# A change to a kernel

A Trainium2 kernel in Tile. Each change is traced through the code before it is run; then its result is given, and at the end why.

## The inputs

From the reference program:

~~~python
D_MODEL = 1024
BATCH = 1
SEQ = 1024
DEPTH = 1
DEC_BATCH = 1
DEC_SEQ = 64
PAST_LEN = 512
CHUNK = 64
Q_BLOCK = 128
NORM_EPS = 1e-6
SSM_D_INNER = 2 * D_MODEL
SSM_HEAD_DIM = 64
SSM_HEADS = SSM_D_INNER // SSM_HEAD_DIM
SSM_GROUPS = 4
SSM_HEADS_PER_GROUP = SSM_HEADS // SSM_GROUPS
SSM_D_STATE = 128
SSM_CONV = 4
SSM_CONV_DIM = SSM_D_INNER + 2 * SSM_GROUPS * SSM_D_STATE
DT_MIN = 1e-3
DT_MAX = 1e-1
ATT_HEADS = 8
ATT_HEAD_DIM = 64
ATT_QK_WIDTH = 2 * ATT_HEADS * ATT_HEAD_DIM
ATT_V_WIDTH = ATT_HEADS * 2 * ATT_HEAD_DIM
ROPE_THETA = 500000.0
ROT_DIM = ATT_HEAD_DIM // 4
D_FF = 2816
FFN_CONV = 3
IN_SIZES = (SSM_D_INNER, SSM_CONV_DIM, SSM_HEADS, ATT_QK_WIDTH, ATT_QK_WIDTH, ATT_V_WIDTH, D_MODEL, D_MODEL)
IN_WIDTH = sum(IN_SIZES)
kernel_name = "hybrid_ssd_diffattn_convffn_stream_step"
~~~

The reference program's inputs, by name, type and shape:

~~~text
x_prompt: float32 [1, 1024, 1024]
x_sample: float32 [1, 64, 1024]
cache_k: float32 [1, 1, 512, 16, 64]
cache_v: float32 [1, 1, 512, 8, 128]
state_ssm: float32 [1, 1, 32, 64, 128]
state_ssm_conv: float32 [1, 1, 3, 3072]
state_ffn_conv: float32 [1, 1, 2, 2816]
norm_mix_w: float32 [1, 1024]
w_in: float32 [1, 1024, 10272]
ssm_conv_w: float32 [1, 4, 3072]
ssm_conv_b: float32 [1, 3072]
ssm_dt_bias: float32 [1, 32]
ssm_a_log: float32 [1, 32]
ssm_d: float32 [1, 32]
ssm_norm_w: float32 [1, 2048]
q_norm_w: float32 [1, 64]
k_norm_w: float32 [1, 64]
lambda_q1: float32 [1, 64]
lambda_k1: float32 [1, 64]
lambda_q2: float32 [1, 64]
lambda_k2: float32 [1, 64]
subln_w: float32 [1, 128]
w_branch_ssm: float32 [1, 2048, 1024]
w_branch_attn: float32 [1, 1024, 1024]
w_out: float32 [1, 1024, 1024]
norm_ffn_w: float32 [1, 1024]
w_up: float32 [1, 1024, 5632]
ffn_conv_w: float32 [1, 3, 2816]
ffn_conv_b: float32 [1, 2816]
w_down: float32 [1, 2816, 1024]
~~~

## The kernel

This version passes the check below. Parts that the changes do not touch are left out, as marked.

~~~python
import math
from itertools import chain
from contextlib import ExitStack
import concourse.bass as bass
import concourse.tile as tile
from concourse import mybir
from concourse._compat import with_exitstack
F32 = mybir.dt.float32
R32 = mybir.dt.float32r
AF = mybir.ActivationFunctionType
ALU = mybir.AluOpType
AX = mybir.AxisListType
PSUM = bass.MemoryType.PSUM
DRAM = bass.MemoryType.DRAM
P = 128
D = 1024
KT = D // P
TP, TS = 1024, 64
T = TP + TS
PAST = 512
WIDE = ((0, 384), (384, 384), (768, 320))
EPS = 1e-6
LAMBDA_INIT = 0.8 - 0.6 * math.exp(0.0)
NEG = -1.0e30
DFF = 2816
FT = DFF // P
NORM = (128, 256, 192, 192, 192, 128)
LN_EXP = "natural_log_exp_and_others"
DOWN = (8, 6, 8)
QW = T // 4
RW = 2 * QW + 4
ROWS = dict(fa=8, fb=8, fu=4, fs=2, fp=2, fh=2)
PARTS = ("b11", "t2", "b21", "t3", "t1", "t4", "b22")
FPADW = 2 + TP + 2 + TS
FCONVW = FPADW - 2
CONV_TILES = 24
B_Q, B_K, B_V, B_Z, B_X, B_G = 0, 8, 16, 20, 36, 60
WMAX = 4 * (256 + 16)
ATT_ORDER = (7, 0, 6, 1, 5, 2, 8, 4, 3)
BG = 8
TURNS = ((0, 1), (2,), (3,), (4,), (5,), (6, 7))
QR = 10
QSQ = 1
BF = 3
NXR = 4
NSQ = 3
QUICK = 400
AT = 4
AHEAD_IN = 100
AHEAD = 100
ZR = 3
LAST = 200
ATT_STEPS = 1.9
SCAN_STEPS = 1.5
BRANCH_AT = 4
def group(g):
    return 16 + g, 20 + g, *range(4 * g, 4 * g + 4)
ORDER = (("g", (15, 14)), ("z", range(4)), ("c", group(0)), ("g", range(13, 7, -1)), ("c", group(1)), ("c", group(2)),
         ("z", range(4, 8)), ("c", group(3)), ("z", range(8, 16)), ("g", range(7, 1, -1)))
O_MIX, O_FFN, O_CW, O_CB, O_SN, O_D = 0, 8, 16, 112, 136, 152
O_QN, O_KN, O_FW, O_FB, O_CS = 168, 176, 184, 250, 272
O_FS, O_DTB, O_AL, O_SUB, O_LAM = 344, 388, 420, 452, 580
N_PRM = 836
@with_exitstack
def hybrid_layer(ctx: ExitStack, tc: tile.TileContext, xT, prm, cst, rope, wvd, win, wbs, wba, wout, wup, wdn,
                 ckT, cv, st0, yT, kT, v, ssm, conv, ffn):
    nc = tc.nc
    V, S, G, PE = nc.vector, nc.scalar, nc.gpsimd, nc.tensor
    act = S.activation
    load = nc.sync.dma_start
    dram = ctx.enter_context(tc.tile_pool(name="dram", bufs=1, space=DRAM))
    cp = ctx.enter_context(tc.tile_pool(name="cp", bufs=1))
    def scratch(name, shape, dt=F32):
        return dram.tile(shape, dt, name=name, tag=name)
# ... lines 75 to 83 left out
    par = cp.tile([P, N_PRM], F32, name="par")
    con = cp.tile([P, 4 * P], F32, name="con")
    ident, ones, tri, blk = (con[:, i * P : (i + 1) * P] for i in range(4))
    eps_t = cp.tile([P, 1], F32, name="eps_t")
    V.memset(eps_t, EPS)
    def col(o):
        return par[:, o : o + 1]
    pm = ctx.enter_context(tc.tile_pool(name="pm", bufs=2, space=PSUM))
    more, at_bank = (None, 0), 0
    def acc(w):
        nonlocal at_bank
        pool, n = more
        at_bank = (at_bank + 1) % (n + 2)
        pool, tag = (pool, "mx") if at_bank < n else (pm, "mm")
        t = pool.tile([P, 512], F32, name=tag, tag=tag)
        return t[:, :w]
    wp = tc.alloc_tile_pool(name="wp", bufs=1, side="right")
    xn_pool = tc.alloc_tile_pool(name="xn", bufs=1, side="right")
    def rows_by_part(name):
        return [[xn_pool.tile([P, KT, w], R32, name=f"{name}_{u}{x}", tag=f"{u}{x}") for u in ("hi", "lo")]
                for x, (c, w) in enumerate(WIDE)]
    xn = rows_by_part("xn")
    extra, turn, ahead, quick = None, 0, AHEAD_IN, QUICK
    def weights(block, k, m, pool=None):
        nonlocal turn
        if pool is None:
            turn = (turn + 1) % 3
        p, b = (pool, 1) if pool is not None else (extra, 1) if extra is not None and turn == 0 else (wp, 2)
        w = p.tile([P, WMAX], F32, name="w_f", tag="w_f", bufs=b)
        hi = p.tile([P, WMAX], R32, name="w_hi", tag="w_hi", bufs=b)
        lo = p.tile([P, WMAX], R32, name="w_lo", tag="w_lo", bufs=b)
        w, hi, lo = (t[:, : k * m].rearrange("p (k m) -> p k m", k=k) for t in (w, hi, lo))
        with tc.high_priority(ahead):
            load(out=w, in_=block.rearrange("p (k m) -> p k m", k=k))
            S.copy(hi, w)
            V.tensor_tensor(out=lo, in0=w, in1=hi, op=ALU.subtract)
        return hi, lo
    def product(ps, terms):
        n = len(terms)
        for i, (a_hi, a_lo, b_hi, b_lo) in enumerate(terms):
            PE.matmul(ps, a_hi, b_hi, start=i == 0, stop=False)
            PE.matmul(ps, a_hi, b_lo, start=False, stop=False)
            PE.matmul(ps, a_lo, b_hi, start=False, stop=i == n - 1)
    def project(block, evac):
        w_hi, w_lo = weights(block, KT, P)
        for (c, w), (hi, lo) in zip(WIDE, xn):
            ps = acc(w)
            product(ps, [(w_hi[:, k], w_lo[:, k], hi[:, k], lo[:, k]) for k in range(KT)])
            with tc.high_priority(quick or ahead):
                evac(ps, c, w)
            yield
    def branch(stage, side, src, wts, gates, adds, out):
        parts = rows_by_part("b")
        for (c, w), (hi, lo) in zip(WIDE, parts):
            for k in range(8):
                if stage is None:
                    for u, t in enumerate((hi, lo)):
                        load(out=t[:, k].bitcast(F32), in_=src[D * u + P * k : D * u + P * (k + 1), c : c + w])
                else:
                    t = stage()[:, :w]
                    load(out=t, in_=src[P * k : P * (k + 1), c : c + w])
                    S.copy(hi[:, k], t)
                    V.tensor_tensor(out=lo[:, k], in0=t, in1=hi[:, k], op=ALU.subtract)
        for ms in TURNS:
            wt = [weights(wts[m], KT, P) for m in ms]
            for (c, w), (hi, lo) in zip(WIDE, parts):
                for m, (w_hi, w_lo) in zip(ms, wt):
                    beside = []
                    for d, r0 in ([(g_sc, gates)] if gates is not None else []) + [(d, 0) for d in adds]:
                        t = side()[:, :w]
                        load(out=t, in_=d[r0 + P * m : r0 + P * (m + 1), c : c + w])
                        beside.append(t)
                    to = beside[0] if beside else side()[:, :w]
                    ps = acc(w)
                    product(ps, [(w_hi[:, k], w_lo[:, k], hi[:, k], lo[:, k]) for k in range(KT)])
                    with tc.high_priority(ahead):
                        if not beside:
                            S.copy(to, ps)
                        elif not adds:
                            V.scalar_tensor_tensor(to, to, 1.0, ps, ALU.add, ALU.mult)
                        else:
                            V.tensor_tensor(out=beside[1], in0=beside[1], in1=ps, op=ALU.add)
                    if adds:
                        V.scalar_tensor_tensor(to, to, 1.0, beside[1], ALU.add, ALU.mult)
                        V.tensor_tensor(out=to, in0=to, in1=beside[2], op=ALU.add)
                    out(m, c, to)
                    yield
    def store(dst):
        return lambda m, c, t: load(out=dst[P * m : P * (m + 1), c : c + t.shape[1]], in_=t)
    def run(gen):
        for _ in gen:
            pass
    def rstd_of(pool, out, mean, w, tag, scale=1.0, top=384, t=None):
        t = t or [pool.tile([P, top], F32, name=f"{tag}{i}", tag=f"{tag}{i}") for i in range(2)]
        u, r = (x[: out.shape[0], :w] for x in t)
        act(u, mean, AF.Ln, bias=eps_t[: out.shape[0]], scale=scale)
        act(r, u, AF.Exp, scale=-0.5)
        act(u, r, AF.Square, scale=math.sqrt(0.5 * scale))
        V.scalar_tensor_tensor(u, mean, EPS / scale, u, ALU.add, ALU.mult)
        V.scalar_tensor_tensor(out, u, -1.5, r, ALU.add, ALU.mult)
    dq = tc.alloc_tile_pool(name="dq", bufs=1)
    nacum, decs = (dq.tile([P, 9, 32], F32, name=n) for n in ("nacum", "decs"))
    dtt = dq.tile([P, 2, 9, 32], F32, name="dtt")
    dt_tok, dtw = dtt[:, 0], dtt[:, 1]
    conv_o = dq.tile([P, CONV_TILES, 6], F32, name="conv_o")
    s1 = ExitStack()
    ps1 = s1.enter_context(tc.tile_pool(name="ps1", bufs=1, space=PSUM))
    more = s1.enter_context(tc.tile_pool(name="psx", bufs=3, space=PSUM)), 3
    def stat(w):
        t = ps1.tile([P, 512], F32, name="st", tag="st", bufs=3)
        return t[:, :w]
    st = tc.alloc_tile_pool(name="st", bufs=1, side="right")
    extra = tc.alloc_tile_pool(name="wx1", bufs=1, side="right")
    first = tc.alloc_tile_pool(name="wx0", bufs=1, side="right")
    with tc.tile_pool(name="nx", bufs=1) as nx:
        S.preload_act_table_set(LN_EXP)
        c = 0
        for x, w in enumerate(NORM):
            xc = nx.tile([P, KT, max(NORM)], F32, name="xc", tag="xc", bufs=3)
            ps = stat(w)
            for k in range(KT):
                load(out=xc[:, k, :w], in_=xT[:, k, c : c + w])
                if x == 0 and k == 3:
                    load(out=con, in_=cst)
            if x == 0:
# ... lines 209 to 211 left out
            for k in range(KT):
                sq = nx.tile([P, max(NORM)], F32, name="nsq", tag="nsq", bufs=NSQ)
                if k % 2:
                    (G if x else V).tensor_tensor(out=sq[:, :w], in0=xc[:, k, :w], in1=xc[:, k, :w], op=ALU.mult)
                else:
                    act(sq[:, :w], xc[:, k, :w], AF.Square)
                PE.matmul(ps, ones, sq[:, :w], start=k == 0, stop=k == KT - 1)
            rs = nx.tile([P, max(NORM)], F32, name="nrs", tag="nrs", bufs=2)
            rstd_of(nx, rs[:, :w], ps, w, "nn", 1.0 / D, max(NORM))
            for k in range(KT):
                xr = nx.tile([P, max(NORM)], F32, name="nxr", tag="nxr", bufs=NXR)
                (G if k % 3 == 2 else V).tensor_tensor(out=xr[:, :w], in0=xc[:, k, :w], in1=rs[:, :w], op=ALU.mult)
                hi, lo = (t[:, k, c % 384 : c % 384 + w] for t in xn[c // 384])
                act(hi, xr[:, :w], AF.Copy, scale=col(O_MIX + k))
                V.scalar_tensor_tensor(lo, xr[:, :w], col(O_MIX + k), hi, ALU.mult, ALU.subtract)
            c += w
    def staged(name):
        return st.tile([P, 384], F32, name=name, tag="zr", bufs=ZR)
    def values(f, dt=None, pools=(None, None)):
        m = 256 if dt is None else 272
        w2 = [weights(win[B_V + 2 * f - 4 + u] if dt is None else wvd[2 * f + u], 4, m, pools[u]) for u in range(2)]
        for i in range(9):
            n = min(P, T - i * P)
# ... lines 235 to 248 left out
    for _ in range(9):
# ... lines 250 to 253 left out
    with tc.tile_pool(name="qk", bufs=1) as qk:
        rp = qk.tile([P, 2, T], F32, name="rp")
        load(out=rp, in_=rope)
        wq8 = qk.tile([P, 8], F32, name="wq8")
        V.tensor_scalar_mul(wq8, par[:, O_QN : O_QN + 8], 0.125)
        def row(name, w=T):
            t = qk.tile([P, T], F32, name=name, tag="qr", bufs=QR)
            return t[:, :w]
        def split_out(src, j, n, to):
            hi = qk.tile([P, T], R32, name="qh", tag="qh", bufs=2)[:, :n]
            lo = qk.tile([P, T], R32, name="ql", tag="ql", bufs=2)[:, :n]
            S.copy(hi, src)
            V.tensor_tensor(out=lo, in0=src, in1=hi, op=ALU.subtract)
            for u, t in enumerate((hi, lo)):
                load(out=to[D * u + P * j : D * u + P * (j + 1), :], in_=t.bitcast(F32))
        def heads(blk0, wcol, to, plain):
            ss = row("ss")
            rows = [row("qr") for _ in range(KT)]
            def block(j):
                r = rows[j]
                def evac(ps, c, w):
                    S.copy(r[:, c : c + w], ps)
                    if j == 0:
                        act(ss[:, c : c + w], ps, AF.Square)
                    else:
                        sq = qk.tile([P, 384], F32, name="qsq", tag="qsq", bufs=QSQ)
                        act(sq[:, :w], ps, AF.Square)
                        V.tensor_tensor(out=ss[:, c : c + w], in0=ss[:, c : c + w], in1=sq[:, :w], op=ALU.add)
                return project(win[blk0 + j], evac)
            tiles = [block(j) for j in range(KT)]
            run(chain(*tiles))
            rs = qk.tile([P, T], F32, name="qrs", tag="qrs")
# ... lines 286 to 289 left out
            def finish(j):
                if plain is not None:
                    load(out=plain[P * j : P * (j + 1), :], in_=rows[j])
                split_out(rows[j], j, T, to)
# ... lines 294 to 298 left out
            for c in (0, T // 2):
                cs = slice(c, c + T // 2)
                t1 = qk.tile([P, T // 2], F32, name="t1", tag="t1")
                t2 = qk.tile([P, T // 2], F32, name="t2", tag="t2")
# ... lines 303 to 311 left out
        def steps():
            small = lambda n: qk.tile([P, 9, 32], F32, name=n, tag=n)
# ... lines 314 to 327 left out
            an = qk.tile([P, 32], F32, name="an")
# ... lines 329 to 359 left out
    more = None, 0
# ... lines 361 to 363 left out
    cv_pool = tc.alloc_tile_pool(name="cv", bufs=1, side="right")
    def gate_tiles(tiles):
        for j in tiles:
            def evac(ps, c, w):
                gt = staged("gt")[:, :w]
                act(gt, ps, AF.Tanh, scale=0.5)
                load(out=g_sc[P * j : P * (j + 1), c : c + w], in_=gt)
            yield from project(win[B_G + j], evac)
    def z_tiles(tiles):
        for j in tiles:
            def evac(ps, c, w):
                zr = staged("zr")[:, :w]
                act(zr, ps, AF.Tanh, scale=0.5)
                V.scalar_tensor_tensor(zr, zr, 1.0, ps, ALU.add, ALU.mult)
                load(out=z_sc[P * j : P * (j + 1), c : c + w], in_=zr)
            yield from project(win[B_Z + j], evac)
    def conv_tiles(tiles):
        for f in tiles:
            tail = None
            def evac(ps, c, w):
                nonlocal tail
                n = min(w, TP - c)
                pre = cv_pool.tile([P, 387], F32, name="pre", tag="pre", bufs=2)
                cc = cv_pool.tile([P, 384], F32, name="cc", tag="cc", bufs=3)
# ... lines 388 to 409 left out
    def stream():
        for kind, which in ORDER:
            yield from {"c": conv_tiles, "z": z_tiles, "g": gate_tiles}[kind](which)
        two = [gate_tiles([j]) for j in (1, 0)]
        for _ in WIDE:
            for u in two:
                yield next(u)
    filler, spare = stream(), 0.0
    def fill(rate):
        nonlocal spare
        spare += rate
        while spare >= 1:
            next(filler, None)
            spare -= 1
    with (tc.tile_pool(name="ak", bufs=1) as ak, tc.tile_pool(name="at", bufs=1) as at,
          tc.tile_pool(name="psc", bufs=1, space=PSUM) as psc, tc.tile_pool(name="psa", bufs=1, space=PSUM) as pa):
        def head_tiles(h):
            def fetch(name, n, b, parts):
                t = ak.tile([P, n], R32, name=name, tag=name, bufs=b)
                for lo, src in parts:
                    load(out=t[lo : lo + src.shape[0]].bitcast(F32), in_=src)
                return t
# ... lines 432 to 438 left out
            v_t = ak.tile([P, 9, P], F32, name="v_t", tag="v_t", bufs=2)
            load(out=v_t[:, :8], in_=v[0:TP, P * h : P * (h + 1)].rearrange("(a p) e -> p a e", p=P))
            load(out=v_t[:TS, 8], in_=v[TP:T, P * h : P * (h + 1)])
            cv_t = ak.tile([P, 4, P], F32, name="cv_t", tag="cv_t", bufs=1)
            load(out=cv_t, in_=cv[:, P * h : P * (h + 1)].rearrange("(a p) e -> p a e", p=P))
            return q_t, kh_t, kl_t, ch_t, cl_t, v_t, cv_t
        def attend(h, i, tiles, o_t, ssq, s0):
# ... lines 446 to 448 left out
            sm = at.tile([P, 2], F32, name="sm", tag="sm", bufs=3)
            mx = at.tile([P, 2], F32, name="mx", tag="mx", bufs=3)
            both = None
            sc = []
            for c in range(2):
                if nk <= 512:
                    if both is None:
                        both = psc.tile([P, 1024], F32, name="sc", tag="sc", bufs=2)
                    ps = both[:, 512 * c : 512 * c + 512]
                else:
                    ps = psc.tile([P, 1024], F32, name="sc", tag="sc", bufs=2)
# ... lines 460 to 480 left out
            for c in range(2):
                p_t = at.tile([P, 1024], F32, name="p_t", tag="p_t", bufs=4)
# ... lines 483 to 491 left out
            for b0 in range(0, nb, 4):
                pt = pa.tile([P, 512], F32, name="pt", tag="pt", bufs=2)
                a4 = at.tile([P, 512], F32, name="a_t", tag="a_t", bufs=AT)
# ... lines 495 to 508 left out
            po = pa.tile([P, 512], F32, name="po", tag="pt", bufs=2)
# ... lines 510 to 521 left out
        def head_out(h, o_t, ssq, s0):
            ms, rs, t0, t1 = (at.tile([P, 9], F32, name=n, tag=n, bufs=2) for n in ("ms", "ors", "on0", "on1"))
# ... lines 524 to 530 left out
            V.tensor_tensor(out=t1, in0=ms, in1=t0, op=ALU.mult)
            V.scalar_tensor_tensor(rs, t1, 1.5, t0, ALU.add, ALU.mult)
            for b0 in range(0, 9, 4):
                pt = pa.tile([P, 512], F32, name="pt2", tag="pt", bufs=2)
                top = min(9, b0 + 4)
                for i in range(b0, top):
                    n = min(P, T - i * P)
                    V.scalar_tensor_tensor(o_t[:n, i], o_t[:n, i], rs[:n, i : i + 1], wsub[:n], ALU.mult, ALU.mult)
                    PE.transpose(pt[:, (i - b0) * P : (i - b0) * P + n], o_t[:n, i], ident[:n, :n])
                w = min(T, top * P) - b0 * P
                hi, lo = (at.tile([P, 512], R32, name=n, tag="a_t", bufs=AT)[:, :w] for n in ("oh", "ol"))
                S.copy(hi, pt[:, :w])
                V.tensor_tensor(out=lo, in0=pt[:, :w], in1=hi, op=ALU.subtract)
                for u, t in enumerate((hi, lo)):
                    load(out=o_sc[D * u + P * h : D * u + P * (h + 1), b0 * P : b0 * P + w], in_=t.bitcast(F32))
        tiles = head_tiles(0)
        lam = at.tile([P, 4], F32, name="lam")
        lt = at.tile([P, 512], F32, name="lt", tag="a_t", bufs=AT)[:, :64]
        wsub = at.tile([P, P], F32, name="wsub")
# ... lines 550 to 555 left out
        nlam = at.tile([P, 1], F32, name="nlam")
        V.tensor_tensor(out=nlam, in0=lam[:, 1:2], in1=lam[:, 0:1], op=ALU.subtract)
        V.tensor_scalar_add(nlam, nlam, -LAMBDA_INIT)
        late = []
        for h in range(8):
            if h:
                tiles = head_tiles(h)
            o_t = at.tile([P, 9, P], F32, name="o_t", tag="o_t", bufs=2)
            ssq = at.tile([P, 9], F32, name="ssq", tag="ssq", bufs=2)
            s0 = at.tile([P, 9], F32, name="s0", tag="s0", bufs=2)
            V.memset(ssq, 1.0)
            V.memset(s0, 1.0)
            last = None
            for x, i in enumerate(ATT_ORDER):
                unit = attend(h, i, tiles, o_t, ssq, s0)
                next(unit)
                if last is not None:
                    run(last)
                last = unit
                for f in late:
                    f()
                late = []
                fill(ATT_STEPS)
            run(last)
            late = [lambda h=h, o=o_t, q=ssq, s=s0: head_out(h, o, q, s)]
        late[0]()
    with (tc.tile_pool(name="sin", bufs=1) as sin, tc.tile_pool(name="sp", bufs=1) as sp,
          tc.tile_pool(name="psi", bufs=1, space=PSUM) as psi, tc.tile_pool(name="pss", bufs=1, space=PSUM) as pss):
        more = psi, 1
        def fetch(g, c, w):
            t = sin.tile([P, 6, 384], F32, name="in", tag="in", bufs=2)
            z = sin.tile([P, 4, 384], F32, name="zin", tag="zin", bufs=2)[:, :, :w]
            four = slice(4 * P * g, 4 * P * (g + 1))
            for u in range(2):
                load(out=t[:, u, :w], in_=x_sc[P * (16 + 4 * u + g) : P * (17 + 4 * u + g), c : c + w])
            for d, src in ((t[:, 2:, :w], x_sc), (z, z_sc)):
                load(out=d, in_=src[four, c : c + w].rearrange("(j p) t -> p j t", p=P))
            return t[:, 0:2], t[:, 2:6], z
        def front(g, ch, o, bx, xs):
            L = P if ch < 8 else TS
            c0, cs = P * ch, slice(o, o + L)
            h8 = slice(8 * g, 8 * g + 8)
            bc = sin.tile([P, 8, P], F32, name="bc", tag="bc", bufs=4)
            load(out=bc[:, :, :L], in_=a_sc[h8, c0 : c0 + L].unsqueeze(0).to_broadcast([P, 8, L]))
            e2 = sp.tile([P, 4, P], F32, name="e2", tag="e2", bufs=3)
# ... lines 601 to 603 left out
            tr = psi.tile([P, 512], F32, name="tr", tag="tr")
            for j in range(4):
                PE.transpose(tr[:L, P * j : P * (j + 1)], xs[:, j, cs], ident)
            cb = psi.tile([P, 512], F32, name="cb", tag="cb")
            PE.transpose(cb[:L, 0:P], bx[:, 0, cs], ident)
            PE.matmul(cb[:L, P : P + L], bx[:, 0, cs], bx[:, 1, cs], start=True, stop=True)
            b_cb = sp.tile([P, 2 * P], F32, name="b_cb", tag="b_cb", bufs=3)
            S.copy(b_cb[:L, : P + L], cb[:L, : P + L])
            xx = sp.tile([P, 2, 8, 64], F32, name="xx", tag="xx", bufs=2)
# ... lines 613 to 620 left out
        def back(g, ch, bx, y, state, start, L, cs, bc, e2, b_cb, xdt, xw):
            h8 = slice(8 * g, 8 * g + 8)
            yi = psi.tile([P, 4, P], F32, name="yi", tag="yi")
# ... lines 624 to 628 left out
            if state is not None:
                ye = pss.tile([P, 4, P], F32, name="ye", tag="ye")
# ... lines 631 to 633 left out
                V.tensor_tensor(out=y[:, :, cs], in0=y[:, :, cs], in1=yi[:, :, :L], op=ALU.add)
            else:
                S.copy(y[:, :, cs], yi[:, :, :L])
            up = pss.tile([P, 512], F32, name="stp", tag="stp")
            PE.matmul(up, b_cb[:L, :P], xw[:L].rearrange("p e q -> p (e q)"), start=True, stop=True)
            new = sp.tile([P, 512], F32, name="state", tag="state", bufs=2)
            if state is None:
                S.copy(new, up)
            else:
                G.tensor_tensor(out=new.rearrange("p (e q) -> p e q", e=8), in0=state.rearrange("p (e q) -> p e q", e=8),
                                in1=decs[:, ch, h8].unsqueeze(2).to_broadcast([P, 8, 64]), op=ALU.mult)
# ... lines 645 to 648 left out
        def gated(g, c, w, xs, zt, y):
            for j in range(4):
                V.scalar_tensor_tensor(y[:, j], xs[:, j, :w], col(O_D + 4 * g + j), y[:, j], ALU.mult, ALU.add)
            G.tensor_tensor(out=y, in0=y, in1=zt, op=ALU.mult)
            act(zt, y, AF.Square)
            G.tensor_tensor(out=zt[:, 0:2], in0=zt[:, 0:2], in1=zt[:, 2:4], op=ALU.add)
            G.tensor_tensor(out=zt[:, 0], in0=zt[:, 0], in1=zt[:, 1], op=ALU.add)
        def normed(g, c, w, xs, zt, y):
            rows = slice(4 * P * g, 4 * P * (g + 1))
            part = lambda d: d[rows, c : c + w].rearrange("(j p) t -> p j t", p=P)
            ps = psi.tile([P, 512], F32, name="gst", tag="cb")[:, :w]
            PE.matmul(ps, ones, zt[:, 0], start=True, stop=True)
            rs = sp.tile([P, 384], F32, name="grs", tag="grs", bufs=2)[:, :w]
            with tc.high_priority(ahead):
                S.copy(rs, ps)
            rstd_of(sp, rs, rs, w, "gn", 0.25 / 512)
            for j in range(4):
                V.scalar_tensor_tensor(y[:, j], y[:, j], col(O_SN + 4 * g + j), rs, ALU.mult, ALU.mult)
            load(out=part(y_sc), in_=y)
        def scan():
            spans = [(g, c, w) for g in range(4) for c, w in WIDE]
            steps = [(i, g, c, w, o) for i, (g, c, w) in enumerate(spans) for o in range(0, w, P)]
            got, due = [fetch(*x) for x in spans[:2]], None
            def begin(i, g, c, w, o):
                return front(g, (c + o) // P, o, *got[i][:2])
            coming = begin(*steps[0])
            for n, (i, g, c, w, o) in enumerate(steps):
                now, coming = coming, begin(*steps[n + 1]) if n + 1 < len(steps) else None
                if c == 0 and o == 0:
                    state = None
                    start = sp.tile([P, 512], F32, name="start", tag="start")
                    load(out=start, in_=st0[:, 512 * g : 512 * (g + 1)])
                yield i
                bx, xs, zt = got[i]
                if o == 0:
                    y = sp.tile([P, 4, 384], F32, name="y", tag="y", bufs=2)
                state = back(g, (c + o) // P, bx, y, state, start, *now)
                if o == 1 * P and due is not None:
                    normed(*due)
                if c + o + P >= min(c + w, T):
# ... lines 689 to 692 left out
                    if i + 2 < len(spans):
                        got.append(fetch(*spans[i + 2]))
                    yield i
            with tc.high_priority(LAST):
                gated(*due)
                normed(*due)
            yield i
        def stage():
            return bs.tile([P, 384], F32, name="b_f", tag="b_f", bufs=BF)
        def side():
            return bs.tile([P, 384], F32, name="b_g", tag="b_g", bufs=BG)
        def branch_tiles():
            nonlocal bs
            cv_pool.release()
            st.release()
            bs = tc.alloc_tile_pool(name="bs", bufs=1, side="right")
            yield from branch(None, side, o_sc, wba, D, (), store(m_sc))
            yield from branch(stage, side, y_sc[:D], wbs[0], None, (), store(n_sc))
        bs, late = None, chain(filler, branch_tiles())
        for i in scan():
            if i == BRANCH_AT and late is not None:
                filler, late = late, None
            fill(SCAN_STEPS)
        load(out=conv, in_=conv_o)
        run(filler)
    more = None, 0
    dq.release()
    units = tc.alloc_tile_pool(name="un", bufs=1)
    def unit(pool, tag):
        return pool.tile([P, 4, QW], R32, name=tag, tag=tag)
    mix = [[[unit(units, f"m{q}{h}{x}") for x in range(2)] for h in range(2)] for q in range(4)]
    def mixed(m, c, t):
        w = t.shape[1]
        for q in range(c // QW, -(-(c + w) // QW)):
            a, b = max(c, QW * q), min(c + w, QW * (q + 1))
            hi, lo = (u[:, m % 4, a - QW * q : b - QW * q] for u in mix[q][m // 4])
            S.copy(hi, t[:, a - c : b - c])
            V.tensor_tensor(out=lo, in0=t[:, a - c : b - c], in1=hi, op=ALU.subtract)
    run(branch(stage, side, y_sc[D:], wbs[1], 0, (n_sc, m_sc), mixed))
    bs.release()
    xn_pool.release()
    beyond = tc.alloc_tile_pool(name="un2", bufs=1, side="right")
    rows = tc.alloc_tile_pool(name="rw", bufs=1)
    psf = ctx.enter_context(tc.tile_pool(name="psf", bufs=1, space=PSUM))
    more = psf, 5
    free = [(beyond, f"n{i}") for i in range(12)] + [(units, f"m{q}{h}{x}") for q in range(4) for h in range(2) for x in range(2)]
    taken = [(n, s) for s, n in ((0, "b11"), (1, "b11"), (0, "b21"), (1, "b21"), (0, "t2"), (0, "t3"), (0, "t1"), (0, "t4"),
                                 (0, "b22"), (1, "t2"), (1, "t3"), (1, "t1"), (1, "t4"), (1, "b22"))]
    home = {at: free[2 * i : 2 * i + 2] for i, at in enumerate(taken)}
    def row(tag, name, dt=F32):
        return rows.tile([P, RW], dt, name=name, tag=tag, bufs=ROWS[tag])
    def couple(t):
        return t[:, : 2 * QW].rearrange("p (a t) -> p a t", a=2)
    def split(hi, lo, src):
        S.copy(hi, src)
        V.tensor_tensor(out=lo, in0=src, in1=hi, op=ALU.subtract)
    x1 = [[] for _ in range(4)]
    sums = [None] * 4
    B = {}
    def output(m, quarters):
        w_hi, w_lo = weights(wout[m], KT, P)
        for q in quarters:
            cs = slice(QW * q, QW * (q + 1))
            if m == 0:
                sums[q] = row("fp", "s1")[:, :QW]
            if m % 2 == 0:
                x1[q].append(couple(row(("fa", "fb")[q % 2], "x1")))
            x = x1[q][m // 2][:, m % 2]
            load(out=x, in_=xT[:, m, cs])
            ps = acc(QW)
            product(ps, [(w_hi[:, k], w_lo[:, k], *(u[:, k % 4] for u in mix[q][k // 4])) for k in range(KT)])
            V.scalar_tensor_tensor(x, ps, 0.5, x, ALU.mult, ALU.add)
            load(out=x1_sc[P * m : P * (m + 1), cs], in_=x)
            if m == 0:
                act(sums[q], x, AF.Square)
            else:
                sq = row("fh", "sq")[:, :QW]
                act(sq, x, AF.Square)
                G.tensor_tensor(out=sums[q], in0=sums[q], in1=sq, op=ALU.add)
    def norm(q):
        ps = psf.tile([P, 512], F32, name="st2", tag="st2")[:, :QW]
        PE.matmul(ps, ones, sums[q], start=True, stop=True)
        rs = rows.tile([P, QW], F32, name="rs", tag="rs", bufs=1)
        rstd_of(rows, rs, ps, QW, "n2", 1.0 / D, t=[row("fu", "n2") for _ in range(2)])
        for k in range(KT):
            x = x1[q][k // 2][:, k % 2]
            V.scalar_tensor_tensor(x, x, col(O_FFN + k), rs, ALU.mult, ALU.mult)
    def part(name, s, src):
        hi, lo = B[name, s] = [unit(*at) for at in home[name, s]]
        for j in range(2):
            js = slice(2 * j, 2 * j + 2)
            split(hi[:, js], lo[:, js], src[j])
    def differences(s, eng):
        b11, b21, b12, b22 = x1[s][:2], x1[s][2:], x1[2 + s][:2], x1[2 + s][2:]
        t2 = [couple(row("fs", "t2")) for _ in range(2)]
        for j in range(2):
            eng.tensor_tensor(out=b11[j], in0=b12[j], in1=b11[j], op=ALU.subtract)
        for j in range(2):
            V.tensor_tensor(out=t2[j], in0=b22[j], in1=b11[j], op=ALU.subtract)
        part("t2", s, t2)
        for j in range(2):
            G.tensor_tensor(out=b12[j], in0=b22[j], in1=b12[j], op=ALU.subtract)
        part("t1", s, b11)
        part("t3", s, b12)
        for j in range(2):
            V.tensor_tensor(out=b21[j], in0=b21[j], in1=t2[j], op=ALU.subtract)
        part("t4", s, b21)
        part("b22", s, b22)
    def left_parts(f):
        a = []
        for r in range(2):
            w = wp.tile([P, WMAX], F32, name="w_f", tag="w_f", bufs=2)
            load(out=w[:, :1024], in_=wup[f + r * FT])
            a += [w[:, :512], w[:, 512:1024]]
        q11, q12, q21, q22 = a
        s1, s2 = (row("fs", n)[:, :512] for n in ("ws1", "ws2"))
        G.tensor_tensor(out=s1, in0=q21, in1=q22, op=ALU.add)
        G.tensor_tensor(out=s2, in0=s1, in1=q11, op=ALU.subtract)
        def own(src):
            hi, lo = (row("fa", n, R32)[:, :512] for n in ("wh", "wl"))
            split(hi, lo, src)
            return hi, lo
        yield own(q11)
        yield own(s2)
        yield own(q12)
        G.tensor_tensor(out=q21, in0=q11, in1=q21, op=ALU.subtract)
        yield own(q21)
        t = [wp.tile([P, WMAX], R32, name=n, tag=n, bufs=2) for n in ("w_hi", "w_lo")]
        for i, src in enumerate((s1, q22)):
            hi, lo = (x[:, 512 * i : 512 * i + 512] for x in t)
            split(hi, lo, src)
            yield hi, lo
        G.tensor_tensor(out=s2, in0=q12, in1=s2, op=ALU.subtract)
        hi, lo = (wp.tile([P, WMAX], R32, name=n, tag=n, bufs=2)[:, :512] for n in ("w_hi", "w_lo"))
        split(hi, lo, s2)
        yield hi, lo
    for m in range(KT):
        output(m, (0, 1))
    for q in range(2):
        norm(q)
        part("b11", q, x1[q][:2])
        part("b21", q, x1[q][2:])
    for m in range(KT):
        output(m, (2,))
    norm(2)
    differences(0, G)
    for m in range(KT):
        output(m, (3,))
    ready = list(left_parts(0))
    norm(3)
    differences(1, V)
    ffn_o = rows.tile([P, FT, 4], F32, name="ffn_o")
    def hidden_row(r):
        name, s = PARTS[r % 14 // 2], r % 2
        hi, lo = (unit(*at) for at in home[name, s])
        for j in range(2):
            t = couple(row("fb", "hr"))
            load(out=t, in_=h_sc[P * r : P * (r + 1), 2 * QW * j : 2 * QW * (j + 1)].rearrange("p (a t) -> p a t", a=2))
            split(hi[:, 2 * j : 2 * j + 2], lo[:, 2 * j : 2 * j + 2], t)
        return [u.rearrange("p a t -> p (a t)") for u in (hi, lo)]
    hid = []
    SIDES = [(p, s) for p in range(7) for s in range(2)]
    FIRST = [(p, s) for p in (0, 2) for s in range(2)] + [(p, s) for s in range(2) for p in (1, 3, 4, 5, 6)]
    for f in range(FT):
        coming, after = left_parts(f + 1) if f + 1 < FT else iter(()), []
        pre = [row("fp", "pre") for _ in range(2)]
        hb = [row("fh", "hb") for _ in range(2)]
        u1, u2 = (couple(row("fu", n)) for n in ("u1", "u2"))
        G.memset(pre[0][:, 0:2], 0.0)
        G.tensor_copy(pre[1][:, 482:484], par[:, O_FS + 2 * f : O_FS + 2 * f + 2])
        banks = {}
        def pile(key, p, s, start):
            if start:
                banks[key, s] = acc(QW)
            ps, w, b = banks[key, s], ready[p], B[PARTS[p], s]
            for k in range(4):
                c = slice(P * k, P * (k + 1))
                for i, (x, y) in enumerate(((0, 0), (0, 1), (1, 0))):
                    PE.matmul(ps, w[x][:, c], b[y][:, k], start=start and k == i == 0, stop=k == 3 and i == 2,
                              skip_group_check=not start)
            return ps
        def gate(h):
            n = 544 + 2 * h
            cc = row("fb", "cc")
            cw = lambda i: col(O_FW + 3 * f + i)
            act(cc[:, :n], pre[h][:, :n], AF.Identity, bias=col(O_FB + f), scale=cw(0))
            for i in range(1, 3):
                V.scalar_tensor_tensor(cc[:, :n], pre[h][:, i : i + n], cw(i), cc[:, :n], ALU.mult, ALU.add)
            act(cc[:, :n], cc[:, :n], AF.Silu)
            return cc
        def put(h, cc):
            for o, d, n in ((0, 0, 544),) if h == 0 else ((0, 0, 480), (480, 482, 64)):
                G.tensor_tensor(out=hb[h][:, o : o + n], in0=hb[h][:, o : o + n], in1=cc[:, d : d + n], op=ALU.mult)
            load(out=h_sc[P * f : P * (f + 1), 544 * h : 544 * (h + 1)], in_=hb[h][:, :544])
        for p, s in FIRST if f == 0 else SIDES:
            qs = slice(QW * s, QW * (s + 1))
            if p == 0:
                S.copy(u1[:, s], pile("a", p, s, True))
            elif p == 1:
                V.tensor_tensor(out=u2[:, s], in0=pile("b", p, s, True), in1=u1[:, s], op=ALU.add)
            elif p == 2:
                S.copy(pre[0][:, 2 + QW * s : 2 + QW * (s + 1)], pile("a", p, s, False))
                if s == 1:
                    G.tensor_copy(pre[1][:, 0:2], pre[0][:, 544:546])
                    cc0 = gate(0)
            elif p == 3:
                V.tensor_tensor(out=u1[:, s], in0=pile("b", p, s, False), in1=u1[:, s], op=ALU.add)
            elif p == 4:
                V.tensor_tensor(out=hb[1][:, qs], in0=pile("c", p, s, True), in1=u1[:, s], op=ALU.add)
            elif p == 5:
                V.tensor_tensor(out=hb[0][:, qs], in0=pile("d", p, s, True), in1=u1[:, s], op=ALU.add)
                if s == 1:
                    put(0, cc0)
            else:
                ps = pile("c", p, s, False)
                for o, d, n in ((0, 2, QW),) if s == 0 else ((0, 2 + QW, 208), (208, 484, 64)):
                    V.tensor_tensor(out=pre[1][:, d : d + n], in0=ps[:, o : o + n], in1=u2[:, s, o : o + n], op=ALU.add)
            if s == 1:
                x = next(coming, None)
                if x is not None:
                    after.append(x)
                if f + 1 == FT and p < 4:
                    hid += [hidden_row(len(hid) + i) for i in range(2)]
        G.tensor_copy(ffn_o[:, f, 0:2], pre[1][:, 480:482])
        G.tensor_copy(ffn_o[:, f, 2:4], pre[1][:, 546:548])
        put(1, gate(1))
        ready = after + list(coming)
    load(out=ffn, in_=ffn_o)
    k0, path = 0, (x1_sc, x2_sc, x3_sc, yT)
    for g, n in enumerate(DOWN):
        while len(hid) < min(FT, k0 + n):
            hid.append(hidden_row(len(hid)))
        for m in range(KT):
            o = 1024 * k0 + P * n * m
            w_hi, w_lo = weights(wdn[:, o : o + P * n], n, P)
            for c, w in WIDE:
                x = row("fa", "xa")[:, :w]
                load(out=x, in_=path[g][P * m : P * (m + 1), c : c + w])
                ps = acc(w)
                product(ps, [(w_hi[:, i], w_lo[:, i], *(u[:, c : c + w] for u in hid[k0 + i])) for i in range(n)])
                V.tensor_tensor(out=x, in0=x, in1=ps, op=ALU.add)
                load(out=path[g + 1][P * m : P * (m + 1), c : c + w], in_=x)
            if g < 2 and len(hid) < FT and (g == 0 and len(hid) < 14 or g == 1):
                hid.append(hidden_row(len(hid)))
        k0 += n
    rows.release()
    beyond.release()
    units.release()
    wp.release()
def pack(inputs):
    import numpy as np
    A = {k: np.asarray(a) for k, a in inputs.items()}
    def blocks(w, m=P):
        k, n = w.shape
        return np.ascontiguousarray(w.reshape(k // P, P, n // m, m).transpose(2, 1, 0, 3).reshape(n // m, P, -1))
    def rows(v):
        return v.reshape(-1, P).T
    w = A["w_in"][0]
    cut = np.cumsum([0, 2048, 3072, 32, 1024, 1024, 1024, 1024, 1024])
    z, xbc, dt, q, k, v, gs, ga = (w[:, a:b] for a, b in zip(cut[:-1], cut[1:]))
    by_dim = lambda x: x.reshape(D, 16, 64).transpose(0, 2, 1).reshape(D, D)
    vb = v.reshape(2, 4, P, 4, 256).transpose(3, 0, 2, 1, 4)
    db = dt.reshape(2, 4, P, 2, 16).transpose(3, 0, 2, 1, 4)
    wvd = np.concatenate([vb[:2], db], 4).reshape(4, P, -1)
    vb = vb[2:].reshape(4, P, 1024)
# ... lines 958 to 960 left out
    for n in DOWN:
        s = wd[P * k0 : P * (k0 + n)].reshape(n, P, 8, P).transpose(1, 2, 0, 3)
        parts.append(s.reshape(P, -1))
        k0 += n
    x = np.concatenate([A["x_prompt"][0], A["x_sample"][0]], 0)
    rep = lambda a: np.broadcast_to(a.reshape(1, -1), (P, a.size))
    hd = lambda a: np.repeat(a.reshape(8, 8).T, 16, axis=0)
    prm = np.concatenate([
        rows(A["norm_mix_w"][0]), rows(A["norm_ffn_w"][0]),
        A["ssm_conv_w"][0].reshape(4, 24, P).transpose(2, 1, 0).reshape(P, 96), rows(A["ssm_conv_b"][0]),
        rows(A["ssm_norm_w"][0]), rows(np.repeat(A["ssm_d"][0], 64)),
        hd(A["q_norm_w"][0]), hd(A["k_norm_w"][0]),
        A["ffn_conv_w"][0].reshape(3, FT, P).transpose(2, 1, 0).reshape(P, 3 * FT), rows(A["ffn_conv_b"][0]),
        A["state_ssm_conv"][0, 0].reshape(3, 24, P).transpose(2, 1, 0).reshape(P, 72),
        A["state_ffn_conv"][0, 0].reshape(2, FT, P).transpose(2, 1, 0).reshape(P, 2 * FT),
        rep(A["ssm_dt_bias"][0]), rep(A["ssm_a_log"][0]), rep(A["subln_w"][0]),
        rep(A["lambda_q1"][0]), rep(A["lambda_k1"][0]), rep(A["lambda_q2"][0]), rep(A["lambda_k2"][0]),
# ... lines 978 to 986 left out
    return {
        "xT": f(x.T.reshape(KT, P, T).transpose(1, 0, 2)), "prm": f(prm), "cst": f(cst), "rope": f(rope),
        "wvd": f(wvd), "win": f(win), "wbs": f(blocks(A["w_branch_ssm"][0]).reshape(8, P, 2, 1024).transpose(2, 0, 1, 3)),
        "wba": f(blocks(A["w_branch_attn"][0])), "wout": f(blocks(A["w_out"][0])), "wup": f(blocks(A["w_up"][0])),
        "wdn": f(np.concatenate(parts, 1)),
        "ckT": f(A["cache_k"][0, 0].transpose(2, 1, 0).reshape(D, PAST)),
# ... lines 993 to 995 left out
_OUTS = [((D, T), "float32"), ((D, T), "float32"), ((T, D), "float32"), ((2, P, 2 * D), "float32"),
         ((P, CONV_TILES, 6), "float32"), ((P, FT, 4), "float32")]
def unpack(got):
    import numpy as np
# ... lines 1000 to 1010 left out
def kernel(**inputs):
    import numpy as _np
    import concourse.bacc as _bacc
    import concourse.tile as _tile
    from concourse import mybir as _mybir
    from concourse.bass_utils import run_bass_kernel_spmd as _run
    nc = _bacc.Bacc("TRN2", target_bir_lowering=False, num_devices=1)
    arrays, args = {}, []
    for name, a in pack(inputs).items():
        arrays[f"in_{name}_dram"] = a
        args.append(nc.dram_tensor(f"in_{name}_dram", a.shape, _mybir.dt.from_np(a.dtype), kind="ExternalInput").ap())
    for i, (shape, dtype) in enumerate(_OUTS):
        dt = _mybir.dt.from_np(_np.dtype(dtype))
        args.append(nc.dram_tensor(f"out_{i}_dram", shape, dt, kind="ExternalOutput").ap())
    with _tile.TileContext(nc, schedule_with_timeline_sim=True) as tc:
# ... lines 1026 to 1029 left out
~~~

## The check

Each version is built for the chip and then run in the instruction-level simulator with its race detector on. The run must end, and the outputs must be finite and agree with the reference within bounds. A version can fail by a data race, a semaphore race, a deadlock, NaN or inf, wrong values, a read of memory that it has not written, or a refusal by the build. The simulator fills memory that was never written with NaN and refuses most reads of bytes that still belong to an earlier tile. Tile gives a tile its slot at its first write; tiles of one tag take their slots in the order in which the code first writes them, while other ready work may be reordered; a deadlock over slots is found when the kernel is built.

## Change 1, to the kernel above

~~~diff
--- before.py
+++ after.py
@@ -28,8 +28,7 @@
 LN_EXP = "natural_log_exp_and_others"
 DOWN = (8, 6, 8)
 QW = T // 4
-RW = 2 * QW + 4
-ROWS = dict(fa=8, fb=8, fu=4, fs=2, fp=2, fh=2)
+ROWS = dict(fa=8, fb=8, fu=4, fs=2, fp=3, fh=2)
 PARTS = ("b11", "t2", "b21", "t3", "t1", "t4", "b22")
 FPADW = 2 + TP + 2 + TS
 FCONVW = FPADW - 2
@@ -734,13 +733,13 @@
     beyond = tc.alloc_tile_pool(name="un2", bufs=1, side="right")
     rows = tc.alloc_tile_pool(name="rw", bufs=1)
     psf = ctx.enter_context(tc.tile_pool(name="psf", bufs=1, space=PSUM))
-    more = psf, 5
+    more = ctx.enter_context(tc.tile_pool(name="psm", bufs=5, space=PSUM)), 5
     free = [(beyond, f"n{i}") for i in range(12)] + [(units, f"m{q}{h}{x}") for q in range(4) for h in range(2) for x in range(2)]
     taken = [(n, s) for s, n in ((0, "b11"), (1, "b11"), (0, "b21"), (1, "b21"), (0, "t2"), (0, "t3"), (0, "t1"), (0, "t4"),
                                  (0, "b22"), (1, "t2"), (1, "t3"), (1, "t1"), (1, "t4"), (1, "b22"))]
     home = {at: free[2 * i : 2 * i + 2] for i, at in enumerate(taken)}
     def row(tag, name, dt=F32):
-        return rows.tile([P, RW], dt, name=name, tag=tag, bufs=ROWS[tag])
+        return rows.tile([P, 2 * QW + 4 * (tag in ("fb", "fp"))], dt, name=name, tag=tag, bufs=ROWS[tag])
     def couple(t):
         return t[:, : 2 * QW].rearrange("p (a t) -> p a t", a=2)
     def split(hi, lo, src):
@@ -749,8 +748,10 @@
     x1 = [[] for _ in range(4)]
     sums = [None] * 4
     B = {}
-    def output(m, quarters):
-        w_hi, w_lo = weights(wout[m], KT, P)
+    def output(m, quarters, w=[None] * KT):
+        if w[m] is None:
+            w[m] = weights(wout[m], KT, P)
+        w_hi, w_lo = w[m]
         for q in quarters:
             cs = slice(QW * q, QW * (q + 1))
             if m == 0:
@@ -772,8 +773,10 @@
     def norm(q):
         ps = psf.tile([P, 512], F32, name="st2", tag="st2")[:, :QW]
         PE.matmul(ps, ones, sums[q], start=True, stop=True)
-        rs = rows.tile([P, QW], F32, name="rs", tag="rs", bufs=1)
-        rstd_of(rows, rs, ps, QW, "n2", 1.0 / D, t=[row("fu", "n2") for _ in range(2)])
+        t = [row("fu", "n2") for _ in range(2)]
+        rs = t[1][:, :QW]
+        rstd_of(rows, rs, ps, QW, "n2", 1.0 / D, t=t)
+        yield
         for k in range(KT):
             x = x1[q][k // 2][:, k % 2]
             V.scalar_tensor_tensor(x, x, col(O_FFN + k), rs, ALU.mult, ALU.mult)
@@ -826,22 +829,28 @@
         hi, lo = (wp.tile([P, WMAX], R32, name=n, tag=n, bufs=2)[:, :512] for n in ("w_hi", "w_lo"))
         split(hi, lo, s2)
         yield hi, lo
+    def first_half():
+        for q in range(2):
+            yield from norm(q)
+            yield
+            part("b11", q, x1[q][:2])
+            yield
+            part("b21", q, x1[q][2:])
+            yield
     for m in range(KT):
         output(m, (0, 1))
-    for q in range(2):
-        norm(q)
-        part("b11", q, x1[q][:2])
-        part("b21", q, x1[q][2:])
-    for m in range(KT):
-        output(m, (2,))
-    norm(2)
+    todo = first_half()
+    for m, qs in *((m, (2, 3)) for m in range(6)), (6, (2,)), (7, (2,)), (6, (3,)), (7, (3,)):
+        output(m, qs)
+        next(todo, None)
+    run(todo)
+    left = {0: list(left_parts(0))}
+    coming = left_parts(1)
+    run(norm(2))
     differences(0, G)
-    for m in range(KT):
-        output(m, (3,))
-    ready = list(left_parts(0))
-    norm(3)
-    differences(1, V)
-    ffn_o = rows.tile([P, FT, 4], F32, name="ffn_o")
+    run(norm(3))
+    differences(1, G)
+    ffn_o = tri[:, : 4 * FT].rearrange("p (f c) -> p f c", c=4)
     def hidden_row(r):
         name, s = PARTS[r % 14 // 2], r % 2
         hi, lo = (unit(*at) for at in home[name, s])
@@ -850,11 +859,7 @@
             load(out=t, in_=h_sc[P * r : P * (r + 1), 2 * QW * j : 2 * QW * (j + 1)].rearrange("p (a t) -> p a t", a=2))
             split(hi[:, 2 * j : 2 * j + 2], lo[:, 2 * j : 2 * j + 2], t)
         return [u.rearrange("p a t -> p (a t)") for u in (hi, lo)]
-    hid = []
-    SIDES = [(p, s) for p in range(7) for s in range(2)]
-    FIRST = [(p, s) for p in (0, 2) for s in range(2)] + [(p, s) for s in range(2) for p in (1, 3, 4, 5, 6)]
-    for f in range(FT):
-        coming, after = left_parts(f + 1) if f + 1 < FT else iter(()), []
+    def pair(f):
         pre = [row("fp", "pre") for _ in range(2)]
         hb = [row("fh", "hb") for _ in range(2)]
         u1, u2 = (couple(row("fu", n)) for n in ("u1", "u2"))
@@ -864,7 +869,7 @@
         def pile(key, p, s, start):
             if start:
                 banks[key, s] = acc(QW)
-            ps, w, b = banks[key, s], ready[p], B[PARTS[p], s]
+            ps, w, b = banks[key, s], left[f][p], B[PARTS[p], s]
             for k in range(4):
                 c = slice(P * k, P * (k + 1))
                 for i, (x, y) in enumerate(((0, 0), (0, 1), (1, 0))):
@@ -884,7 +889,9 @@
             for o, d, n in ((0, 0, 544),) if h == 0 else ((0, 0, 480), (480, 482, 64)):
                 G.tensor_tensor(out=hb[h][:, o : o + n], in0=hb[h][:, o : o + n], in1=cc[:, d : d + n], op=ALU.mult)
             load(out=h_sc[P * f : P * (f + 1), 544 * h : 544 * (h + 1)], in_=hb[h][:, :544])
-        for p, s in FIRST if f == 0 else SIDES:
+        at = yield
+        for _ in range(14):
+            p, s = at
             qs = slice(QW * s, QW * (s + 1))
             if p == 0:
                 S.copy(u1[:, s], pile("a", p, s, True))
@@ -907,16 +914,48 @@
                 ps = pile("c", p, s, False)
                 for o, d, n in ((0, 2, QW),) if s == 0 else ((0, 2 + QW, 208), (208, 484, 64)):
                     V.tensor_tensor(out=pre[1][:, d : d + n], in0=ps[:, o : o + n], in1=u2[:, s, o : o + n], op=ALU.add)
+                if s == 1:
+                    G.tensor_copy(ffn_o[:, f, 0:2], pre[1][:, 480:482])
+                    G.tensor_copy(ffn_o[:, f, 2:4], pre[1][:, 546:548])
+                    put(1, gate(1))
+            at = yield
+    def begun(f):
+        u = pair(f)
+        next(u)
+        return u
+    def more_left(f):
+        x = next(coming, None)
+        if x is not None:
+            left.setdefault(f, []).append(x)
+    hid = []
+    pairs = [begun(0), begun(1)]
+    early = [(p, s) for p in (0, 2) for s in range(2)]
+    rest = [[(p, s) for s in range(2) for p in (1, 3, 4, 5, 6)], [(p, s) for p in (1, 3, 4, 5, 6) for s in range(2)]]
+    for at in early:
+        pairs[0].send(at)
+        if at[1] == 1 and at[0] == 0:
+            more_left(1)
+    for _ in range(2):
+        more_left(1)
+    for at in early:
+        pairs[1].send(at)
+    for i, at in enumerate(rest[0]):
+        pairs[0].send(at)
+        if i >= 6:
+            more_left(1)
+    left[1] += coming
+    for f in range(1, FT):
+        coming = left_parts(f + 1) if f + 1 < FT else iter(())
+        u = pairs[1] if f == 1 else begun(f)
+        for p, s in rest[1] if f == 1 else [(p, s) for p in range(7) for s in range(2)]:
+            u.send((p, s))
             if s == 1:
-                x = next(coming, None)
-                if x is not None:
-                    after.append(x)
+                more_left(f + 1)
                 if f + 1 == FT and p < 4:
                     hid += [hidden_row(len(hid) + i) for i in range(2)]
-        G.tensor_copy(ffn_o[:, f, 0:2], pre[1][:, 480:482])
-        G.tensor_copy(ffn_o[:, f, 2:4], pre[1][:, 546:548])
-        put(1, gate(1))
-        ready = after + list(coming)
+        if f + 1 < FT:
+            left.setdefault(f + 1, []).extend(coming)
+        del left[f]
     load(out=ffn, in_=ffn_o)
     k0, path = 0, (x1_sc, x2_sc, x3_sc, yT)
     for g, n in enumerate(DOWN):
~~~

### Trace

1. The diff, in order.
 - `RW` is removed and `ROWS` now has `fp=3`. Slots of fa, fu, fs and fh become 544 columns; fb and fp stay at 548.
 - `more` becomes a new PSUM pool `psm` with bufs=5.
 - `output` gains a default list `w` that keeps the handles of `weights(wout[m], ...)`. This touches tags w_f, w_hi and w_lo.
 - `norm` becomes a generator. The `rs` tile is dropped for `t[1]` of tag fu.
 - `first_half` interleaves the norms and parts of q=0,1 with the outputs of q=2,3. The order of `left_parts(0)`, `differences(0)` and `output(.., (3,))` changes (tags fa, fs, fp). `differences(1)` goes to G.
 - `ffn_o` becomes a view of `tri`.
 - The f loop becomes the generator `pair`, driven by `send`, with `left` as a dictionary.

2. `RW` was 2*272+4 = 548.
 - Users of the four spare columns: `pre` (up to column 548, tag fp) and `cc` (546, tag fb). Both keep 548.
 - `hb` is sliced to `:544`, x1, u1, u2 and t2 go through `couple` (544), ws and wh use 512, and xa uses 384. All fit in 544.
 - Row bytes before: 26*2192 + 1088 + 352 = 58432. After: 16*2176 + 11*2192 = 58928. The growth in row bytes, before padding, is 496.

3. PSUM: `pm` has tag mm with 2 banks, `psf` has tag st2 with 1, `psm` has tag mx with 5. That is 8 banks of 2 KiB, which the Trainium skill gives as the whole of PSUM. In `acc`, n = 5, so `at_bank` runs modulo 7: values 0 to 4 take mx, 5 and 6 take mm. Each tag's tiles are written in code order. This fits.

4. `norm` with `rs = t[1]`.
 - In `rstd_of`, u is t[0] and r is t[1], and `out` is also t[1].
 - The last line is `V.scalar_tensor_tensor(out, u, -1.5, r, ALU.add, ALU.mult)`, so out and r are exactly the same bytes, element for element at the same address. No shifted overlap arises.
 - The x loop then reads `rs` after the `yield`, and tile tracking keeps t[1] alive until then. Values match the old ones.

5. The cached weights. `def output(m, quarters, w=[None] * KT)` builds one list when the function is defined, and every call shares it.
 - First loop: `output(0, (0, 1))` sets w[0], and so on through w[7].
 - Second loop: `output(0, (2, 3))` finds w[0] set and multiplies with the first-pass tiles. The same holds for all m.
 - So each w_hi/w_lo pair has its last reader in the second loop.
 - Slots: `p, b = (pool, 1) if pool is not None else (extra, 1) if extra is not None and turn == 0 else (wp, 2)`. `pool` is None here. wp gives 2 slots per tag. The lines that may reset `extra` are partly left out, so it may add at most 1. At most 3 pairs can be live, and 8 are asked for.

6. Is there an order that lets w[0] go early?
 - The question is whether the scheduler could run `output(0, (2, 3))` before the fourth weight pair is needed. The release of w[0] depends on all its accessors, which include the matmuls of q=2,3 for m=0.
 - Those matmuls write PSUM tiles from `acc(QW)`, tags mx and mm. The first loop makes 16 such tiles (m 0..7, q 0,1). The second loop's first tiles come after them under the same tags.
 - Tiles of one tag are first written in code order. With 16 tiles over a cycle of 7, both tags have members for m=3 to m=7: m=7 alone supplies tiles 15 and 16, and m=4 to m=7 together supply eight consecutive tiles, which cover every residue.
 - The second-loop matmuls of m=0 therefore wait for the first writes of tiles belonging to m≥4.
 - Those need w[m] for m≥4. With 3 slots, w[3] needs the slot of one of w[0..2]; with 2 slots, w[2] already does.
 - The cycle closes: a later weight pair waits for the release of w[0], that waits for `output(0, (2, 3))`, that waits for its PSUM turn behind m≥4, and that waits for the later weights. The x rows have the same ordering: x1[2] in tag fa is first written after x1[0] of m=6.
 - `tc.high_priority(ahead)` around the weight writes changes priority only and gives no slot. This is a slot deadlock on every schedule.

7. Tag fp under the new order. `sums[0]`, `sums[1]` and `sums[2]` take the three slots, and `sums[3]` is first written in `output(0, (2, 3))`. It needs `sums[0]` back, whose last reader is the matmul in `norm(0)`, traced right after by `next(todo, None)`. That matmul writes st2, not mx, and does not read `sums[3]`. No cycle forms here.

8. Tags fa and fs around `left = {0: list(left_parts(0))}`, now ahead of `differences(0, G)`.
 - fa has 8 slots. x1[0] and x1[2] hold four each, all eight.
 - fs has 2 slots. `ws1` and `ws2` are first written before the two `t2` tiles of `differences(0)`.
 - `ws2` is last read by `split(hi, lo, s2)` at the end of `left_parts(0)`, after G rewrites it; that rewrite must follow `own(s2)`, its earlier reader.
 - `own(q11)` and `own(s2)` need four fa slots. Only the two b12 tiles (x1[2][:2]) can be freed without t2, by `part("t3", ...)`. Tiles b11, b22 and b21 are all read by, or with, the t2 computations.
 - So `own(q11)` may get its pair, whose release needs the later piles, while `own(s2)` waits for b11, b21 or b22. Those wait for t2, t2 waits for an fs slot, and the second t2 waits for `ws2`, which waits for `own(s2)`.
 - This is a second cycle, independent of step 6. Before the change `differences(0, G)` was written first, so t2 held and freed fs before ws1.

9. `ffn_o` as a view of `tri`: 4*22 = 88 columns of 128, so it stays in bounds. Each f writes all four of its columns (0:2 and 2:4) before `load(out=ffn, in_=ffn_o)`. The remaining readers of `tri` are in left-out lines and precede this in code. Tracking on `con` orders the writes after them. `ones`, read in `norm`, lies in other columns.

10. The generator `pair`: `begun` runs it to `at = yield`, and 14 sends run 14 bodies, the last ending at the trailing `yield`. Pair 0 gets 4+10 and pair 1 gets 4+10. In pair 0, `fp` wants pre tiles for f=0 and f=1, four in 3 slots. `pre[1]` of pair 1 is the fourth, and it is first written by `G.tensor_copy(pre[1][:, 482:484], ...)`. It waits for pair 0's pre[0], whose last reader is `gate(0)`, reached in the early sends. That closes without trouble.
 `left[1]` receives one item, then two, before pair 1's p=2; index 2 exists.

11. Weighing. Steps 6 and 8 each give a slot cycle that no reordering of ready work opens, and the build finds such a cycle before any value is computed. Step 6 is met first. The forecast is a deadlock reported when the kernel is built, from eight cached weight pairs in two or three slots.

Verdict before the run: it deadlocks (chance of passing: 3 in 100).

### Result

The version deadlocked.

~~~text
DeadlockException: Deadlock detected!
Tile w_hi_17678 (needed by I-17681, InstTensorCopy from kernel.py::117) is waiting for a slot of tag 'w_hi' (without tag= or offset=, a tile's tag is its name) of pool 'wp' (bufs=2); all of that tag's slots are held by w_hi_17542, w_hi_17610.
Tile w_f_17815 (needed by I-17818, InstDMACopy from kernel.py::116) is waiting for a slot of tag 'w_f' (without tag= or offset=, a tile's tag is its name) of pool 'wp' (bufs=2); all of that tag's slots are held by w_f_17677, w_f_17747.
If the tiles on a line above must be live at the same time, raise bufs= for their tag or give some of them another tag.
  line 1064, in kernel: with _tile.TileContext(nc, schedule_with_timeline_sim=True) as tc:
~~~

## Trying a fix

Step 6 holds. w_hi_17542 and w_hi_17610 are the pairs of m=0 and m=1, kept in the two wp slots; w_hi_17678 belongs to m=2. w_f_17677 and w_f_17747, for m=2 and m=3, then block w_f_17815, m=4. Only the (3,) calls need cached weights.

~~~diff
--- before.py
+++ after.py
@@ -750,5 +750,5 @@
     B = {}
     def output(m, quarters, w=[None] * KT):
-        if w[m] is None:
+        if quarters != (3,):
             w[m] = weights(wout[m], KT, P)
         w_hi, w_lo = w[m]
~~~

Each pass reloads its weights; only w[6] and w[7] survive to the (3,) calls, exactly the two wp slots. The hidden risk is fs and fa. The split of s1 uses wp and frees ws1; t2[0] can then free b11[0], b21[0] and b22[0], enough for own(s2). Two b12 tiles serve own(q11). Later ws2 frees t2[1]. No slot cycle remains visible, though left-out lines and the new pair order leave some doubt. Chance of passing: 88 in 100.

The patched version passed the check.

The run confirms that reloading cures the fault for the check and that no second slot cycle stops the build; the patched version was not run on a chip. It gives up reuse from the (0, 1) pass to the later passes, which two slots could not hold, and keeps reuse for m=6 and m=7. Assigning the message's w_hi and w_f tiles to values of m is inferred from the order and spacing of their numbers; it is not printed.

## Why change 1 failed

The message and the check give the rule: a tile waits for a slot of its tag, and tiles of one tag are first written in code order. A cached pair therefore holds its slot until its last reader, even when that reader comes a whole pass later.

Before the change, each call of `output` loaded its own pair and read it only in that call, so the slots rotated.

On a chip. The build stops while the instructions are being ordered, so no program exists and nothing reaches a chip.

The trace in hindsight. The forecast was right. Steps 5 and 6 decided it: cached pairs outlive the first pass while their readers wait behind it. Step 5's doubt about `extra` is settled as far as needed: the waiting tile is in `wp` with bufs=2.

Step 8 is false where it says "the second t2 waits for `ws2`" and closes a cycle from that. `ws1` is released without `own(s2)`, once its readers, the last of them the `s1` split into w_hi/w_lo, are done. The first t2 takes that slot; its j=0 work can free b11[0], b22[0] and b21[0]. With the two b12 tiles that makes five fa slots, and own(q11) plus own(s2) need four. The second t2 need not wait for `ws2` either: it can take the first t2's slot once that tile's split and its b21[0] update are done. The patched version keeps this order and passes. Step 11 repeats the error with "each give a slot cycle".

To carry over. When a change caches tiles from a rotating tag for a later pass, count how many must stay live before the first later reader can run, and compare that with bufs. Before claiming a second slot cycle, follow each tile of the tag to its own last reader, since one early release can open it.
